# A change to a kernel

A Trainium2 kernel in raw Bass. Each change is traced through the code before it is run; then its result is given, and at the end why.

## The inputs

From the reference program:

~~~python
D_MODEL = 1024
BATCH = 1
SEQ = 512
DEPTH = 1
N_META = 16
CHUNK = 128
ROPE_BASE = 10000.0
EPS = 1e-6
MLA_HEADS = 8
MLA_Q_LORA = 384
MLA_KV_LORA = 256
MLA_NOPE = 64
MLA_ROPE = 32
MLA_V = 64
MLA_QK = MLA_NOPE + MLA_ROPE
RET_HEADS = 8
RET_DK = 64
RET_DV = 128
PEER_HEADS = 8
PEER_NKEYS = 128
PEER_EXPERTS = PEER_NKEYS * PEER_NKEYS
PEER_DQ = 128
PEER_TOPK = 16
PEER_BLOCK = 256
IN_SIZES = (MLA_Q_LORA, MLA_KV_LORA, MLA_ROPE, RET_HEADS * RET_DK, RET_HEADS * RET_DK,
            RET_HEADS * RET_DV, RET_HEADS * RET_DV, D_MODEL, D_MODEL)
IN_WIDTH = sum(IN_SIZES)
POOL_WINDOWS = (2, 4, 8, 16)
POOL_GROUPS = len(POOL_WINDOWS)
POOL_WIDTH = D_MODEL // 2
POOL_GW = POOL_WIDTH // POOL_GROUPS
N_HEADS = 16
HEAD_DIM = 64
N_KV_GROUPS = 2
HPG = N_HEADS // N_KV_GROUPS
NSA_WIDTH = N_HEADS * HEAD_DIM
KV_WIDTH = N_KV_GROUPS * HEAD_DIM
CMP_LEN = 32
CMP_STRIDE = 16
CMP_HIDDEN = 256
SEL_BLOCK = 64
N_SEL = 16
WINDOW = 512
Q_BLOCK = 64
SEL_BONUS = 1e4
NEG_INF = -1e30
def setup_inputs(seed=0):
    out = dict(first_inputs(seed))
    for name, value in second_inputs(seed + 1).items():
        if name != "x":
            out[name + "_2"] = value
    return out
def setup_inputs(seed=0):
    import zlib
    import numpy as np
    out = dict(_drawn_inputs(seed))
    spreads = {}
    factors = {'g_q_lora': 7.112,
     'g_kv_lora': 6.195,
     'g_qk_q': 7.521,
     'g_qk_k': 6.839,
     'g_ret_gn': 24.659,
     'pe_k_2': 57.013,
     'pe_v_2': 36.078,
     'g_ffn': 7.332,
     'norm_mix_2': 7.263,
     'pool_scale_2': 4.249,
     'w_ck1_2': 5.246,
     'w_ck2_2': 5.031,
     'norm_mlp_2': 3.056}
    for name, (base, spread) in spreads.items():
        noise = np.random.default_rng([zlib.crc32(name.encode()), seed]).standard_normal(out[name].shape)
        drawn = base * np.exp(spread * noise) if base else spread * noise
        out[name] = __import__('jax').numpy.asarray(drawn.astype(out[name].dtype))
    for name, factor in factors.items():
        out[name] = (out[name] * factor).astype(out[name].dtype)
    return out
~~~

## The kernel

This version passes the check below. Parts that the changes do not touch are left out, as marked.

~~~python
from contextlib import ExitStack
import numpy as np
import concourse.bass as bass
from concourse import mybir
F32 = mybir.dt.float32
U32 = mybir.dt.uint32
ALU = mybir.AluOpType
ACT = mybir.ActivationFunctionType
AX_X = mybir.AxisListType.X
P = 128
D = 1024
S = 512
NT = S // P
META = 16
L = META + S
KT = D // P
EPS = 1e-6
NEG = -1e30
LOWEST = -3.0e38
Q_LORA, KV_LORA, MH, NOPE, MROPE, MV = 384, 256, 8, 64, 32, 64
QK = NOPE + MROPE
RH, RDK, RDV = 8, 64, 128
PH, PK, TOPK = 8, 128, 16
PICKS = PH * TOPK
C_Q, C_KV, C_RQ, C_RK = 0, Q_LORA, Q_LORA + KV_LORA + MROPE, Q_LORA + KV_LORA + MROPE + RH * RDK
C_RV = C_RK + RH * RDK
# ... lines 27 to 32 stand in the diff
HPG = NH // NG
KVW = NG * HD
CMP_LEN, CMP_STRIDE, CMP_HID = 32, 16, 256
NCMP = S // CMP_STRIDE - CMP_LEN // CMP_STRIDE + 1
WINDOW, SEL_BLOCK, N_SEL = 512, 64, 16
D_FF = 4 * D
E_Q = POOL_W
E_KC = E_Q + NH * HD
E_KS = E_KC + 2 * KVW
E_GN = E_KS + 4 * KVW
E_GM = E_GN + 3 * NH
# ... lines 44 to 50 stand in the diff
PAD = 16
def constants():
    def rope(pos, half):
        inv = (10000.0 ** (-np.arange(half, dtype=np.float32) / half)).astype(np.float32)
        ang = (np.asarray(pos, np.float32)[:, None] * inv[None]).astype(np.float32)
        return np.stack([np.cos(ang), np.sin(ang)], 1).astype(np.float32)
    def tiles(a, tiles_with_meta):
        out = np.zeros((P, NT + tiles_with_meta) + a.shape[1:], np.float32)
        if tiles_with_meta:
            out[:META, 0] = a[:META]
            a = a[META:]
        out[:, tiles_with_meta:] = a.reshape((NT, P) + a.shape[1:]).swapaxes(0, 1)
        return out
    r = np.arange(P)
    gamma = 1.0 - 2.0 ** (-5.0 - np.arange(RH))
    steps = np.arange(L)[None, :] - r[:, None]
    decay = np.where(steps[:, None] >= 0, gamma[None, :, None] ** np.maximum(steps, 0)[:, None] * RDK ** -0.5, 0.0)
    t = np.arange(S)
    ends = np.arange(NCMP) * CMP_STRIDE + CMP_LEN - 1
    seen = (ends[None] <= t[:, None]).astype(np.float32)
    counts = np.stack([1.0 / np.minimum(np.arange(PAD) + 1, w) for w in WINDOWS])
    c = {
        "identity": np.eye(P),
        "rope_mla": tiles(rope(np.arange(L), MROPE // 2), 1),
        "rope_ret": tiles(rope(np.arange(L), RDK // 2), 1),
        "rope_nsa": tiles(rope(t, HD // 2), 0),
        "rope_cmp": rope(ends, HD // 2),
        "decay": decay,
        "causal": np.where(r[None, :] <= r[:, None], 0.0, NEG),
        "cmp_bias": tiles(np.where(seen > 0, 0.0, NEG), 0),
        "cmp_seen": tiles(seen, 0),
        "inv_count": np.broadcast_to(counts[None], (P,) + counts.shape),
        "iota": np.broadcast_to(np.arange(TOPK)[None], (P, TOPK)),
    }
    return {k: np.ascontiguousarray(v, dtype=np.float32) for k, v in c.items()}
class Core:
    def __init__(self, nc):
        self.nc = nc
        self.w = self.picks = self.psum = self.h = self.identity = self.gain = self.semaphore = None
class Item:
    def __init__(self, q, keys, columns, biases, blocks, seen, gates, out, add):
        self.q, self.keys, self.columns, self.biases = q, keys, columns, biases
        self.blocks, self.seen, self.gates, self.out, self.add = blocks, seen, gates, out, add
def linker(eng, sem):
    count = [0]
    def link(ins):
        count[0] += 1
        ins.then_inc(sem, 1)
        eng.wait_ge(sem, count[0])
    return link
def weight_plan(a):
    def cols(w, c0, n, kt=KT, k0=0):
        return w.rearrange("(k p) n -> p k n", p=P)[:, k0:k0 + kt, c0:c0 + n]
    plan = [("cq", cols(a["w_in"], C_Q, Q_LORA), NT), ("ckv", cols(a["w_in"], C_KV, KV_LORA + MROPE), NT + 1)]
    plan += [(("uq", b), cols(a["w_uq"], 384 * b, 384, 3), NT) for b in range(2)]
    plan += [(("ukv", b), cols(a["w_ukv"], 512 * b, 512, 2), NT + 1) for b in range(2)]
# ... lines 107 to 121 stand in the diff
        second += [(("q", b), cols(a["w_in2"], E_Q + 512 * b, 512), n) for b in range(2)]
        second += [("kcvc", a["w_kcvc"].rearrange("(k p) n -> p k n", p=P), 4), ("kv", cols(a["w_in2"], E_KS, 512), n),
                   ("gn", cols(a["w_in2"], E_GN, 3 * NH), n)]
        second += [("ck1", a["w_ck1"], 2), ("cv1", a["w_cv1"], 2)]
        for b in range(2):
            second += [(("ga", b), cols(a["w_in2"], E_GM + 512 * b, 512), 4), (("yp", b), cols(a["w_proj_pool"], 512 * b, 512, 4), 4),
                       (("gb", b), cols(a["w_in2"], E_GM + D + 512 * b, 512), 4), (("yn", b), cols(a["w_proj_nsa"], 512 * b, 512), 4)]
        second += [(("out", b), cols(a["w_out"], 512 * b, 512), n) for b in range(2)]
        second += [(("ff1", b), cols(a["w_ff1"], 512 * b, 512), 4) for b in range(D_FF // 512)]
        second += [(("ff2", b, k), cols(a["w_ff2"], 512 * b, 512, KT, KT * k), n) for b in range(2) for k in range(4)]
        plan += [((name, half), view, products) for name, view, products in second]
    return plan
class Weights:
    def __init__(self, nc, ctx, plan):
        self.nc, self.plan = nc, plan
        self.ring = ctx.enter_context(nc.sbuf_tensor("weight_ring", [P, RING, SLAB], F32))
        self.landed = [ctx.enter_context(nc.semaphore(f"slab_landed{r}")) for r in range(RING)]
        self.products_done = ctx.enter_context(nc.semaphore("products_done"))
        self.number = {name: i for i, (name, _, _) in enumerate(plan)}
        self.products = [0]
        for _, _, n in plan:
            self.products.append(self.products[-1] + n)
        self.loaded = 0
    def view(self, name):
        i = self.number[name]
        _, kt, n = self.plan[i][1].shape
        return self.ring[:, i % RING, 0:kt * n].rearrange("p (k n) -> p k n", k=kt)
    def load_through(self, sp, name):
        last = -1 if name is None else self.number[name]
        while self.loaded < min(last + 1 + RING, len(self.plan)):
            i = self.loaded
            if i >= RING:
                sp.wait_ge(self.products_done, self.products[i - RING + 1])
            sp.dma_start(self.view(self.plan[i][0]), self.plan[i][1]).then_inc(self.landed[i % RING], 16)
            self.loaded += 1
    def arrived(self, pe, name):
        i = self.number[name]
        pe.wait_ge(self.landed[i % RING], 16 * (i // RING + 1))
    def product(self, name, j):
        return self.products[self.number[name]] + j + 1
class Picks:
    def __init__(self, g, ctx, peer_u, peer_v, expert, gates, shares):
        nc, self.g = g.nc, g
        sb = lambda name, shape: ctx.enter_context(nc.sbuf_tensor(f"picks_{name}", shape, F32))
        self.expert, self.gates, self.x, self.shares = expert, gates, None, shares
        self.rows = sb("rows", [P, GATHERS, D])
        self.product = sb("product", [P, D])
        self.dots, self.active, self.weight = (sb(x, [P, PICKS]) for x in ("dots", "active", "weight"))
        self.landed = [ctx.enter_context(nc.semaphore(f"picks_landed{r}")) for r in range(GATHERS)]
        self.rows_used = ctx.enter_context(nc.semaphore("picks_rows_used"))
        self.steps = [(t, table, k) for t in range(NT) for table in (peer_u, peer_v) for k in range(PICKS)]
        self.peer_u = peer_u
        self.issued = self.used = self.first = self.last = 0
        self.turn = self.turns = 0
        self.weights = 0
        self.active_ready = ctx.enter_context(nc.semaphore("picks_active_ready"))
        self.weight_ready = ctx.enter_context(nc.semaphore("picks_weight_ready"))
    def share(self, tag, turns):
        self.first, self.last = self.last, self.last + self.shares.get(tag, 0)
        self.turn, self.turns = 0, turns
    def issue(self, pool):
        if self.last == self.first:
            return
        while self.issued < min(self.last + GATHERS, len(self.steps)):
            n = self.issued
            t, table, k = self.steps[n]
            if n >= GATHERS:
                pool.wait_ge(self.rows_used, n - GATHERS + 1)
            pool.indirect_dma_start(
                out=self.rows[:, n % GATHERS, :], out_offset=None, in_=table,
                in_offset=bass.IndirectOffsetOnAxis(ap=self.expert[:, t, k:k + 1], axis=0),
            ).then_inc(self.landed[n % GATHERS], 16)
            self.issued += 1
    def after(self, turn):
        return self.first + (self.last - self.first) * min(turn, self.turns) // self.turns
    def activate(self, act, turn=None):
        for t in range(NT):
            dots_end = (2 * t + 1) * PICKS
            if (turn is None and self.last == dots_end) or (
                    turn is not None and self.after(turn - 1) < dots_end <= self.after(turn)):
                act.wait_ge(self.rows_used, dots_end)
                self.g.nc.scalar.activation(self.active[:], self.dots[:], ACT.Gelu).then_inc(self.active_ready, 1)
    def make_weights(self, dve, t):
        dve.wait_ge(self.active_ready, t + 1)
        if t:
            dve.wait_ge(self.rows_used, 2 * t * PICKS)
        self.g.nc.vector.tensor_tensor(self.weight[:], self.active[:], self.gates[:, t, :],
                                       ALU.mult).then_inc(self.weight_ready, 1)
        dve.wait_ge(self.weight_ready, t + 1)
        self.weights = t + 1
    def use(self, dve):
        nc = self.g.nc
        self.turn += 1
        while self.used < self.after(self.turn):
            n = self.used
            t, table, k = self.steps[n]
            if table is not self.peer_u and self.weights == t:
                self.make_weights(dve, t)
            row = self.rows[:, n % GATHERS, :]
            dve.wait_ge(self.landed[n % GATHERS], 16 * (n // GATHERS + 1))
            if n:
                dve.wait_ge(self.rows_used, n)
            if table is self.peer_u:
                ins = nc.vector.tensor_tensor_reduce(out=self.product[:], in0=row, in1=self.x[t], scale=1.0, scalar=0.0,
                                                     op0=ALU.mult, op1=ALU.add, accum_out=self.dots[:, k:k + 1])
            else:
                h = self.g.h[:, t, :]
                ins = nc.vector.scalar_tensor_tensor(out=h, in0=row, scalar=self.weight[:, k:k + 1], in1=h, op0=ALU.mult,
                                                     op1=ALU.add)
            ins.then_inc(self.rows_used, 1)
            self.used += 1
def row_tile(t):
    return (META, slice(0, META)) if t == 0 else (P, slice(META + P * (t - 1), META + P * t))
def evacuations(owners, n):
    return owners[:n + 1].count(owners[n])
def token_major(g, name, t, xT, columns, rows):
    w = g.w.view(name)
    return (name, t, rows, w.shape[2], [(xT[:, k, columns], w[:, k, :]) for k in range(w.shape[1])])
def feature_major(g, name, j, xT, columns):
    w = g.w.view(name)
    return (name, j, P, columns.stop - columns.start,
            [(w[:, k, P * j:P * j + P], xT[:, k, columns]) for k in range(w.shape[1])])
def multiply(g, pe, products, owners, drained):
    for n, (name, j, rows, cols, pairs) in enumerate(products):
        if j == 0:
            g.w.arrived(pe, name)
        if n >= BANKS:
            pe.wait_ge(drained[owners[n - BANKS]], evacuations(owners, n - BANKS))
        for k, (lhsT, rhs) in enumerate(pairs):
            mm = g.nc.tensor.matmul(g.psum[0:rows, n % BANKS, 0:cols], lhsT, rhs, start=(k == 0),
                                    stop=(k == len(pairs) - 1))
        mm.then_inc(g.w.products_done, 1)
def product_stage(g, tag, products, outputs, last_slab, functions=None, ropes=None, loads=()):
    nc = g.nc
    functions = functions or [None] * len(products)
    owners = ["act" if functions[n] or ropes or n % 2 else "dve" for n in range(len(products))]
    with ExitStack() as ctx:
        drained = {e: g.semaphore(f"{tag}_drained_{e}") for e in ("act", "dve")}
        s_link, s_loaded = g.semaphore(f"{tag}_link"), g.semaphore(f"{tag}_loaded")
        if ropes:
            width = max(int(np.prod(src.shape[1:])) for _, (_, src, _) in ropes)
            tmp = [ctx.enter_context(nc.sbuf_tensor(f"{tag}_tmp{i}", [P, width], F32)) for i in range(2)]
# ... lines 264 to 284 left out
        def _(act):
            for n, (name, j, _, _, _) in enumerate(products):
# ... lines 287 to 292 left out
        def _(dve):
            for n, (name, j, _, _, _) in enumerate(products):
# ... lines 295 to 304 left out
def residual_stage(g, tag, names, xT, tiles, last_slab):
    nc = g.nc
    n_tiles = tiles[1] - tiles[0]
    products = [token_major(g, names[b], t, xT, slice(P * t, P * t + P), P) for b in range(2) for t in range(n_tiles)]
    with ExitStack() as ctx:
        drained = {"dve": g.semaphore(f"{tag}_drained")}
        g.picks.share(tag, len(products))
        block = ctx.enter_context(nc.Block())
        @block.gpsimd
        def _(pool):
            g.picks.issue(pool)
        @block.sync
        def _(sp):
            g.w.load_through(sp, last_slab)
        @block.tensor
        def _(pe):
            multiply(g, pe, products, ["dve"] * len(products), drained)
        @block.vector
        def _(dve):
            for n, (name, t, rows, cols, _) in enumerate(products):
                b = n // n_tiles
                h = g.h[:, tiles[0] + t, 512 * b:512 * b + 512]
                g.picks.use(dve)
                dve.wait_ge(g.w.products_done, g.w.product(name, t))
                nc.vector.tensor_tensor(h, h, g.psum[:, n % BANKS, :], ALU.add).then_inc(drained["dve"], 1)
def norm_stage(g, tag, sources, width, outT=None, gain_columns=None, token_out=None, gain_rows=None, loads=None,
# ... lines 331 to 333 left out
    with ExitStack() as ctx:
# ... lines 335 to 361 left out
        def _(act):
# ... lines 363 to 365 left out
            for t, (src, rows, _) in enumerate(sources):
# ... lines 367 to 384 left out
        def _(dve):
# ... lines 386 to 391 left out
            for t, (src, rows, _) in enumerate(sources):
# ... lines 393 to 405 left out
        if outT is not None:
            @block.tensor
            def _(pe):
                for t, (_, rows, _) in enumerate(sources):
# ... lines 410 to 416 left out
def turn_stage(g, tag, sources, rows_out, scale=1.0):
    nc = g.nc
    with ExitStack() as ctx:
# ... lines 420 to 429 left out
        def _(pe):
            for n, (blocks, rows, _) in enumerate(sources):
                if n >= BANKS:
                    pe.wait_ge(s_drained[n % 2], (n - BANKS) // 2 + 1)
                for c, src in enumerate(blocks):
# ... lines 435 to 438 left out
        def _(act):
            for n, (blocks, rows, dst) in enumerate(sources):
# ... lines 441 to 444 left out
        def _(dve):
            for n, (blocks, rows, dst) in enumerate(sources):
# ... lines 447 to 452 left out
    rows, heads, _, half = shape
# ... lines 454 to 476 left out
def mla_qk_stage(g, q, k, k_pe, q_gain, k_gain, rope_table, hnT, gateT, last_slab):
    nc = g.nc
    products = [feature_major(g, ("rg", b), j, hnT, slice(META, L)) for b in range(2) for j in range(4)]
    assert len(products) <= BANKS
    with ExitStack() as ctx:
# ... lines 482 to 504 left out
        def _(act):
            act.wait_ge(s_mean, 1)
            nc.scalar.activation(root[:], mean[:], ACT.Sqrt).then_inc(s_root, 1)
            for i, (name, j, _, _, _) in enumerate(products):
# ... lines 509 to 511 left out
        def _(dve):
            link = linker(dve, s_link)
            link(nc.vector.memset(sums[:], 1.0))
            for i, (x, roped, _, _) in enumerate(units):
# ... lines 516 to 522 left out
            for i, (x, roped, gain, t) in enumerate(units):
# ... lines 524 to 530 left out
def attention_stage(g, tag, items, head_dim, group, buffers=None):
# ... lines 532 to 535 left out
    lag, late = (2, 3) if depth == 4 else (1, 2)
# ... lines 537 to 539 left out
    with ExitStack() as ctx:
# ... lines 541 to 566 left out
        def _(pe):
            for i in range(n_items + late):
# ... lines 569 to 578 left out
                if i >= late:
                    j, it = i - late, items[i - late]
# ... lines 581 to 583 left out
                    for m, (_, keys, v) in enumerate(it.blocks):
# ... lines 585 to 587 left out
                if lag <= i < n_items + lag:
# ... lines 589 to 596 left out
                    for m, (col, keys, _) in enumerate(it.blocks):
# ... lines 598 to 600 left out
        def _(act):
            for i in range(n_items + lag):
# ... lines 603 to 609 left out
                if i >= lag:
# ... lines 611 to 615 left out
                    full = [m for m, b in enumerate(blocks) if m < 4 and b[1] == P]
                    if full:
                        ins = nc.scalar.copy(probsT[:, j % 2, 0:P * len(full)], g.psum[:, 4 + j % 2, 0:P * len(full)])
                    for m, (_, keys, _) in enumerate(blocks):
# ... lines 620 to 624 left out
        def _(dve):
            link = linker(dve, s_link)
            for i in range(n_items + late + 1):
# ... lines 628 to 638 left out
                if i >= late + 1:
                    j, it = i - late - 1, items[i - late - 1]
# ... lines 641 to 659 left out
def retention_stage(g, rqT, rkT, rv, decay, y, decayed, last_slab):
    nc = g.nc
    n_m = NT + 1
    with ExitStack() as ctx:
# ... lines 664 to 670 left out
        def _(pe):
            for h in range(RH + 1):
                if h < RH:
                    part = slice(RDK * (h % 2), RDK * (h % 2) + RDK)
# ... lines 675 to 759 left out
def merge_stage(g, tag, half, names, gate_input, gate_columns, inputs, mergedT):
    nc = g.nc
    gate_a, prod_a, gate_b, prod_b = names
    products, owners = [], []
    width = gate_columns.stop - gate_columns.start
    for b in range(2):
        for gate, prod, (x, columns) in ((gate_a, prod_a, inputs[0]), (gate_b, prod_b, inputs[1])):
            products += [feature_major(g, ((gate, b), half), j, gate_input, gate_columns) for j in range(4)]
            products += [feature_major(g, ((prod, b), half), j, x, columns) for j in range(4)]
            owners += ["act"] * 4 + ["dve"] * 4
    with ExitStack() as ctx:
# ... lines 771 to 786 left out
        def _(act):
            done = 0
            for n, (name, j, _, _, _) in enumerate(products):
# ... lines 790 to 798 left out
        def _(dve):
            done = 0
            for n, (name, j, _, _, _) in enumerate(products):
# ... lines 802 to 804 left out
                out = mergedT[:, 4 * (n // 16) + j, :]
# ... lines 806 to 814 left out
def peer_select_stage(g, tag, t, columns, pqT, keysT, iota, expert, gates):
    nc = g.nc
    with ExitStack() as ctx:
        sb = lambda name, shape, dt=F32: ctx.enter_context(nc.sbuf_tensor(f"{tag}_{name}", shape, dt))
        sem = lambda name: g.semaphore(f"{tag}_{name}")
        scratch = sb("scratch", [P, 2 * PH * PK])
        rest = scratch[:].rearrange("p (n k) -> p n k", n=2 * PH)
        best = sb("best", [P, PH, 2, TOPK])
        at = sb("at", [P, PH, 2, TOPK], U32)
        at_f = sb("at_f", [P, PH, 2, TOPK])
        cand = sb("cand", [P, PH, TOPK, TOPK])
        cand_rest = scratch[:].rearrange("p (h k) -> p h k", h=PH)
        top, pick = sb("top", [P, PH, TOPK]), sb("pick", [P, PH, TOPK], U32)
        part, part_f = sb("part", [P, 2, PH, TOPK], U32), sb("part_f", [P, 2, PH, TOPK])
        equal = scratch[:].rearrange("p (h a b) -> p h a b", h=PH, a=TOPK)
        number = sb("number", [P, 2, PH, TOPK])
        over, weight = sb("over", [P, PH, TOPK]), sb("weight", [P, PH, TOPK])
        total, inverse = sb("total", [P, PH]), sb("inverse", [P, PH])
        s_scores, s_over, s_exp, s_link = (sem(x) for x in ("scores", "over_ready", "exp", "link"))
        g.picks.share(tag, 4 * 3 * PH)
# ... lines 835 to 842 left out
        def _(pe):
            for h in range(PH):
                for half in range(2):
                    rows = slice(64 * half, 64 * half + 64)
                    mm = nc.tensor.matmul(scores(2 * h + half), pqT[rows, h, columns], keysT[rows, :],
# ... lines 848 to 854 left out
        def _(dve):
# ... lines 856 to 875 left out
            top16([(best[:, h, half, :], at[:, h, half, :], scores(2 * h + half), rest[:, 2 * h + half, :])
                   for h in range(PH) for half in range(2)])
            nc.vector.tensor_copy(at_f[:], at[:])
            link(nc.vector.tensor_tensor(cand[:], best[:, :, 0, :].unsqueeze(3).to_broadcast([P, PH, TOPK, TOPK]),
                                         best[:, :, 1, :].unsqueeze(2).to_broadcast([P, PH, TOPK, TOPK]), ALU.add))
            top16([(top[:, h, :], pick[:, h, :], cand[:, h].rearrange("p a b -> p (a b)"), cand_rest[:, h, :])
                   for h in range(PH)])
            nc.vector.tensor_tensor(over[:], top[:], top[:, :, 0:1].to_broadcast([P, PH, TOPK]),
# ... lines 884 to 887 left out
            for half in range(2):
                shape = [P, PH, TOPK, TOPK]
# ... lines 890 to 900 left out
            link(nc.vector.tensor_tensor(gates[:, t, :].rearrange("p (h k) -> p h k", h=PH), weight[:],
                                         inverse[:].unsqueeze(2).to_broadcast([P, PH, TOPK]), ALU.mult))
# ... lines 903 to 911 left out
def compress_input_stage(g, tag, h2T, half, pe_table, kc, last_slab):
    nc = g.nc
    first, last = (P * t // CMP_STRIDE for t in HALVES[half])
    name = ("kcvc", half)
    products = [feature_major(g, name, j, h2T, slice(0, CMP_STRIDE * (last - first))) for j in range(4)]
    with ExitStack() as ctx:
# ... lines 918 to 930 left out
        def _(dve):
            for j in range(4):
                dve.wait_ge(g.w.products_done, g.w.product(name, j))
                for part in range(2):
                    rows = slice(HD * part, HD * part + HD)
                    n0, n1 = max(first - part, 0), min(last - part, NCMP)
# ... lines 937 to 943 left out
def compress_stage(g, tag, half, n, kc, w2, rope_cmp, k_cmpT, v_cmp, last_slab):
    nc = g.nc
    with ExitStack() as ctx:
# ... lines 947 to 962 left out
        def _(pe):
            for x, name in enumerate((("ck1", half), ("cv1", half))):
                g.w.arrived(pe, name)
                w1 = g.w.view(name)
# ... lines 967 to 986 left out
        def _(act):
            for x, name in enumerate((("ck1", half), ("cv1", half))):
# ... lines 989 to 993 left out
        def _(dve):
# ... lines 995 to 998 left out
            view = lambda x: x[:].rearrange("p (h a b) -> p h a b", h=NG, a=2)
            rope(nc, link, view(k_roped), view(k_tok), rope_cmp, tmp)
# ... lines 1001 to 1011 left out
    width = hi - lo
# ... lines 1013 to 1058 left out
def mlp_up_stage(g, tag, half, h2T, aT, last_slab):
    nc = g.nc
    n_slabs = D_FF // 512
    width = P * (HALVES[half][1] - HALVES[half][0])
    products = [feature_major(g, (("ff1", b), half), j, h2T, slice(0, width)) for b in range(n_slabs) for j in range(4)]
    with ExitStack() as ctx:
# ... lines 1065 to 1079 left out
        def _(act):
            for n, (name, j, _, _, _) in enumerate(products):
# ... lines 1082 to 1092 left out
def mlp_down_stage(g, tag, half, aT, last_slab):
    nc = g.nc
    groups = D_FF // P // KT
    first, last = HALVES[half]
    n_tiles = last - first
    with ExitStack() as ctx:
# ... lines 1099 to 1108 left out
        def _(pe):
            for b in range(2):
                for k in range(groups):
                    name = (("ff2", b, k), half)
                    g.w.arrived(pe, name)
                    w = g.w.view(name)
# ... lines 1115 to 1137 left out
def build(nc, a):
    with ExitStack() as whole:
        g = Core(nc)
        alloc = lambda ctx, name, shape, dt=F32: ctx.enter_context(nc.sbuf_tensor(name, shape, dt))
# ... lines 1142 to 1163 left out
        expert, gates = alloc(whole, "expert", [P, NT, PICKS], U32), alloc(whole, "gates_sb", [P, NT, PICKS])
        late_x = alloc(whole, "xn_late", [P, 2, D])
        g.picks = Picks(g, whole, a["peer_u"], a["peer_v"], expert, gates, SHARES)
# ... lines 1167 to 1171 left out
        with ExitStack() as first:
            hnT = alloc(first, "hnT", [P, KT, L])
# ... lines 1174 to 1176 left out
            with ExitStack() as s:
# ... lines 1178 to 1181 left out
                norm_stage(g, "n1", sources, D, outT=hnT, gain_columns=g.gain["g_mix"], loads=loads)
            with ExitStack() as mla:
# ... lines 1184 to 1186 left out
                with ExitStack() as s:
# ... lines 1188 to 1194 left out
                    with ExitStack() as lat:
                        cq, cqT = lend(ynT, [P, NT, Q_LORA]), lend(ynT, [P, 3, S], NT * Q_LORA)
                        ckvT = lend(g.picks.rows, [P, 2, L], (2 * NT + 1) * MH * QK)
                        products = [token_major(g, "cq", t, hnT, row_tile(t + 1)[1], P) for t in range(NT)]
                        outputs = [cq[:, t, :] for t in range(NT)]
                        for t in range(NT + 1):
                            rows, columns = row_tile(t)
                            products.append(token_major(g, "ckv", t, hnT, columns, rows))
                            outputs.append(ckv[0:rows, t, :])
                        product_stage(g, "lat", products, outputs, "ckv")
                        norm_stage(g, "nq", [(cq[:, t, :], P, slice(P * t, P * t + P)) for t in range(NT)], Q_LORA,
                                   outT=cqT, gain_columns=g.gain["g_q_lora"])
                        norm_stage(g, "nkv", [(ckv[0:row_tile(t)[0], t, 0:KV_LORA],) + row_tile(t) for t in range(NT + 1)],
                                   KV_LORA, outT=ckvT, gain_columns=g.gain["g_kv_lora"])
                        products, outputs = [], []
                        for b in range(2):
                            for t in range(NT):
                                products.append(token_major(g, ("uq", b), t, cqT, slice(P * t, P * t + P), P))
                                outputs.append(q[:, t, 384 * b:384 * b + 384])
                        for b in range(2):
                            for t in range(NT + 1):
                                rows, columns = row_tile(t)
                                products.append(token_major(g, ("ukv", b), t, ckvT, columns, rows))
                                heads = slice(4 * b, 4 * b + 4)
                                keys = k_heads[0:rows, t, :].rearrange("p (h d) -> p h d", h=MH)[:, heads, 0:NOPE]
                                vals = v[0:rows, t, :].rearrange("p (h d) -> p h d", h=MH)[:, heads, :]
                                outputs.append([(keys, lambda x: x.rearrange("p (h d) -> p h d", h=4)[:, :, 0:NOPE]),
                                                (vals, lambda x: x.rearrange("p (h d) -> p h d", h=4)[:, :, NOPE:])])
                        product_stage(g, "up", products, outputs, ("ukv", 1), loads=tables)
                    mla_qk_stage(g, q, k_heads, ckv[:, :, KV_LORA:], q_gain, k_gain, table, hnT, ynT, ("rg", 1))
                    sources = []
                    for t in range(NT):
                        for h0 in (0, 4):
                            sources.append(([q[:, t, QK * h:QK * h + QK] for h in range(h0, h0 + 4)], P,
                                            qT[:, h0:h0 + 4, P * t:P * t + P]))
                    turn_stage(g, "tq", sources, QK, scale=QK ** -0.5)
                    sources = []
                    for t in range(NT + 1):
                        rows, columns = row_tile(t)
                        for h0 in (0, 4):
                            sources.append(([k_heads[0:rows, t, QK * h:QK * h + QK] for h in range(h0, h0 + 4)], rows,
                                            kT[:, h0:h0 + 4, columns]))
                    turn_stage(g, "tk", sources, QK)
                items = []
                for t in range(NT):
                    for h in range(MH):
                        lo = 512 - P * (t + 1)
                        vh = v[:, :, MV * h:MV * h + MV]
                        items.append(Item(
                            q=qT[:, h, P * t:P * t + P], columns=(lo, 512 + META),
                            keys=[(kT[:, h, META:META + P * (t + 1)], lo), (kT[:, h, 0:META], 512)],
                            biases=[(causal[:], 512 - P)], seen=None, gates=None, add=False,
                            blocks=[(lo + P * m, P, vh[:, m + 1, :]) for m in range(t + 1)] + [(512, META, vh[0:META, 0, :])],
                            out=o_tok[:, t, MV * h:MV * h + MV]))
                attention_stage(g, "ma", items, MV, 2, (lend(g.picks.rows, [P, 2, S + META]),
                                                        lend(g.picks.rows, [P, 2, 5 * P], 2 * (S + META))))
            clear_semaphores()
            with ExitStack() as ret:
                rqT, rkT = lend(late_x, [P, RH // 2, S]), alloc(ret, "rkT", [P, RH // 2, L])
                rv = alloc(ret, "rv", [P, NT + 1, RH * RDV])
                rq, rk = lend(g.picks.rows, [P, NT, RH * RDK]), lend(g.picks.rows, [P, NT + 1, RH * RDK], NT * RH * RDK)
                decay = alloc(ret, "decay_sb", [P, RH, L])
                products, outputs, ropes = [], [], []
                for name, dst, c0 in (("rq", rq, 0), ("rk", rk, 0), (("rv", 0), rv, 0), (("rv", 1), rv, 512)):
                    for t in range(NT if name == "rq" else NT + 1):
                        i = t + 1 if name == "rq" else t
                        rows, columns = row_tile(i)
                        products.append(token_major(g, name, t, hnT, columns, rows))
                        outputs.append(dst[0:rows, t, c0:c0 + 512])
                        if name in ("rq", "rk"):
                            view = dst[0:rows, t, :].rearrange("p (h a b) -> p h a b", h=RH, a=2)
                            ropes.append((len(products) - 1, (view, view, ret_table[0:rows, i, :, :])))
                product_stage(g, "rp", products, outputs, ("rv", 1), ropes=ropes, loads=[(decay[:], a["decay"])])
                sources = [([rq[:, t, P * c:P * c + P] for c in range(4)], P, rqT[:, :, P * t:P * t + P])
                           for t in range(NT)]
                for t in range(NT + 1):
                    rows, columns = row_tile(t)
                    sources.append(([rk[0:rows, t, P * c:P * c + P] for c in range(4)], rows, rkT[:, :, columns]))
                turn_stage(g, "tr", sources, P)
                y = lend(g.picks.rows, [P, RH, NT * RDV])
                retention_stage(g, rqT, rkT, rv, decay, y, lend(g.picks.rows, [P, 2, RET_WIDTH], RH * NT * RDV), ("rv", 1))
                group_norm_stage(g, y, g.gain["g_ret_gn"], ynT)
            g_ffn = alloc(first, "g_ffn_sb", [P, D])
            keysT, iota = alloc(first, "keysT_sb", [P, PK]), alloc(first, "iota_sb", [P, TOPK])
# ... lines 1279 to 1311 stand in the diff
            kT, kv = alloc(second, "nsa_kT", [HD, 4, S]), alloc(second, "nsa_kv", [P, NT, 512])
            kc = alloc(second, "kc", [P, 2, NG, S])
            k_cmpT, v_cmp = alloc(second, "k_cmpT", [HD, NG, NCMP]), alloc(second, "v_cmp", [NCMP, NG * HD])
            pe_table = alloc(second, "pe_sb", [P, 2, CMP_STRIDE])
            w_pool, w2 = alloc(second, "w_pool_sb", [P, 4, P]), alloc(second, "w2_sb", [P, 2, 2, HD])
            table = alloc(second, "rope_nsa_sb", [P, NT, 2, HD // 2])
            table_cmp = alloc(second, "rope_cmp_sb", [NCMP, 2, HD // 2])
            causal, inv_count = alloc(second, "causal2_sb", [P, P]), alloc(second, "inv_count_sb", [P, 4, PAD])
            bias, seen = alloc(second, "cmp_bias_sb", [P, NT, NCMP]), alloc(second, "cmp_seen_sb", [P, NT, NCMP])
            load_stage(g, "nsa", [(pe_table[:], a["pe_table"]), (w2[:, 0], a["w_ck2"].rearrange("(j p) d -> p j d", p=P)),
                                  (w2[:, 1], a["w_cv2"].rearrange("(j p) d -> p j d", p=P)), (table[:], a["rope_nsa"]),
                                  (table_cmp[:], a["rope_cmp"]), (w_pool[:], a["w_pool"].rearrange("g c d -> c g d")),
                                  (causal[:], a["causal"]), (inv_count[:], a["inv_count"]), (bias[:], a["cmp_bias"]), (seen[:], a["cmp_seen"])])
            assert S // SEL_BLOCK <= N_SEL and WINDOW >= S
            for half, (first_tile, last_tile) in enumerate(HALVES):
                clear_semaphores()
                tiles = range(first_tile, last_tile)
                lo, hi = P * first_tile, P * last_tile
                width = hi - lo
                local = lambda t: slice(P * (t - first_tile), P * (t - first_tile) + P)
                tag = lambda name: f"{name}_{half}"
                with ExitStack() as mixer:
                    h2T, ypT = alloc(mixer, tag("h2T"), [P, KT, width]), alloc(mixer, tag("ypT"), [P, 4, width])
                    o = alloc(mixer, tag("nsa_o"), [P, len(tiles), NH * HD])
                    norm_stage(g, tag("n2"), [(g.h[:, t, :], P, local(t)) for t in tiles], D, outT=h2T,
                               gain_columns=g.gain["norm_mix"])
                    product_stage(g, tag("u"), [feature_major(g, ("u", half), j, h2T, slice(0, width)) for j in range(4)],
                                  [uT[:, j, PAD + lo:PAD + hi] for j in range(4)], ("u", half))
                    pool_stage(g, tag("pool"), uT, (lo, hi), inv_count, w_pool, g.gain["pool_scale"], ypT)
                    with ExitStack() as nsa:
                        qT = alloc(nsa, tag("nsa_qT"), [HD, NH, width])
                        branch_gates = alloc(nsa, tag("branch_gates"), [P, len(tiles), 3 * NH])
                        with ExitStack() as s:
                            q = alloc(s, tag("nsa_q"), [P, len(tiles), NH * HD])
                            products, outputs = [], []
                            for b in range(2):
                                for t in tiles:
                                    products.append(token_major(g, (("q", b), half), t - first_tile, h2T, local(t), P))
                                    outputs.append(q[:, t - first_tile, 512 * b:512 * b + 512])
                            product_stage(g, tag("nq2"), products, outputs, (("q", 1), half))
                            compress_input_stage(g, tag("kc"), h2T, half, pe_table, kc, ("kcvc", half))
                            products, outputs = [], []
                            for t in tiles:
                                products.append(token_major(g, ("kv", half), t - first_tile, h2T, local(t), P))
                                outputs.append(kv[:, t, :])
                            for t in tiles:
                                products.append(token_major(g, ("gn", half), t - first_tile, h2T, local(t), P))
                                outputs.append(branch_gates[:, t - first_tile, :])
                            product_stage(g, tag("nkv2"), products, outputs, ("gn", half),
                                          functions=[None] * len(tiles) + [ACT.Sigmoid] * len(tiles))
                            n_blocks = (hi - CMP_LEN) // CMP_STRIDE + 1
                            compress_stage(g, tag("cmp"), half, n_blocks, kc, w2, table_cmp[0:n_blocks],
                                           k_cmpT[:, :, 0:n_blocks], v_cmp[0:n_blocks, :], ("cv1", half))
                            jobs = []
                            for t in tiles:
                                view = q[:, t - first_tile, :].rearrange("p (h a b) -> p h a b", h=NH, a=2)
                                jobs.append((view, view, table[:, t, :, :]))
                                for c0 in (0, 2 * KVW):
                                    view = kv[:, t, c0:c0 + KVW].rearrange("p (h a b) -> p h a b", h=NG, a=2)
                                    jobs.append((view, view, table[:, t, :, :]))
                            rope_stage(g, tag("nr"), jobs, NH * HD)
                            sources = []
                            for t in tiles:
                                for h0 in range(0, NH, 4):
                                    sources.append(([q[:, t - first_tile, HD * h:HD * h + HD] for h in range(h0, h0 + 4)], P,
                                                    qT[:, h0:h0 + 4, local(t)]))
                            turn_stage(g, tag("tq2"), sources, HD, scale=HD ** -0.5)
                            turn_stage(g, tag("tk2"), [([kv[:, t, c:c + HD] for c in (0, HD, 2 * KVW, 2 * KVW + HD)], P,
                                                        kT[:, :, P * t:P * t + P]) for t in tiles], HD)
                        items = []
                        for t in tiles:
                            for h in range(NH):
                                grp = h // HPG
                                common = dict(q=qT[:, h, local(t)], out=o[:, t - first_tile, HD * h:HD * h + HD])
                                gates3 = branch_gates[:, t - first_tile, 3 * h:3 * h + 3]
                                items.append(Item(
# ... lines 1388 to 1400 left out
                    turn_stage(g, tag("to2"), [([o[:, t - first_tile, P * c:P * c + P] for c in range(c0, c0 + 4)], P,
                                                oT[:, c0:c0 + 4, local(t)]) for t in tiles for c0 in (0, 4)], P)
                    mergedT = alloc(mixer, tag("mergedT2"), [P, KT, width])
                    merge_stage(g, tag("m2"), half, ("ga", "yp", "gb", "yn"), h2T, slice(0, width),
                                ((ypT, slice(0, width)), (oT, slice(0, width))), mergedT)
                    residual_stage(g, tag("out"), [(("out", 0), half), (("out", 1), half)], mergedT, (first_tile, last_tile),
# ... lines 1407 to 1450 left out
    data = arrays(inputs)
# ... lines 1452 to 1457 left out
~~~

## The check

Each version is built for the chip and then run in the instruction-level simulator with its race detector on. The run must end, and the outputs must be finite and agree with the reference within bounds. A version can fail by a data race, a semaphore race, a deadlock, NaN or inf, wrong values, a read of memory that it has not written, or a refusal by the build. The simulator fills memory that was never written with NaN and refuses most reads of bytes that still belong to an earlier tile.

## Change 1, to the kernel above

~~~diff
--- before.py
+++ after.py
@@ -27,6 +27,7 @@
 C_RG = C_RV + RH * RDV
 C_ZA = C_RG + RH * RDV
 C_ZR = C_ZA + D
+STARTS = ((0, 1), (1, NT))
 HALVES = ((0, NT // 2), (NT // 2, NT))
 POOL_W, WINDOWS = 512, (2, 4, 8, 16)
 NH, HD, NG = 16, 64, 2
@@ -44,7 +45,7 @@
 RING = 3
 SLAB = KT * 512
 BANKS = 8
-SHARES = {"sel1": 128, "to_1": 2, "m1_1": 74, "mix_1": 20, "np_1": 12, "pq_1": 20, "sel2": 128, "sel3": 128,
+SHARES = {"to_1": 2, "m1_1": 126, "mix_1": 36, "np_1": 12, "pq_1": 30, "sel1": 50, "sel2": 128, "sel3": 128,
           "n2_0": 9, "u_0": 12, "pool_0": 10, "nq2_0": 20, "kc_0": 14, "nkv2_0": 16, "cmp_0": 26, "nr_0": 12, "tq2_0": 4,
           "tk2_0": 2, "na_0": 225, "to2_0": 4, "m2_0": 50, "out_0": 16, "n3_0": 4, "ff1_0": 42, "ff2_0": 46}
 GATHERS = 8
@@ -107,15 +108,15 @@
     plan += [(("rg", b), cols(a["w_in"], C_RG + 512 * b, 512), 4) for b in range(2)]
     plan += [("rq", cols(a["w_in"], C_RQ, 512), NT), ("rk", cols(a["w_in"], C_RK, 512), NT + 1)]
     plan += [(("rv", b), cols(a["w_in"], C_RV + 512 * b, 512), NT + 1) for b in range(2)]
-    for half in range(len(HALVES)):
-        n = HALVES[half][1] - HALVES[half][0]
+    for run in range(len(STARTS)):
+        n = STARTS[run][1] - STARTS[run][0]
         late = []
         for b in range(2):
             late += [(("za", b), cols(a["w_in"], C_ZA + 512 * b, 512), 4), (("ya", b), cols(a["w_mla_out"], 512 * b, 512, 4), 4),
                      (("zr", b), cols(a["w_in"], C_ZR + 512 * b, 512), 4), (("yr", b), cols(a["w_ret_out"], 512 * b, 512), 4)]
         late += [(("mix", b), cols(a["w_mix_out"], 512 * b, 512), n) for b in range(2)]
         late += [(("pq", b), cols(a["w_peer_q"], 512 * b, 512), 4) for b in range(2)]
-        plan += [((name, half), view, products) for name, view, products in late]
+        plan += [((name, run), view, products) for name, view, products in late]
     for half in range(len(HALVES)):
         n = HALVES[half][1] - HALVES[half][0]
         second = [("u", cols(a["w_in2"], 0, 512), 4)]
@@ -1279,33 +1280,33 @@
             early_x = alloc(first, "xn_early", [P, 2, D])
             g.picks.x = [early_x[:, 0, :], early_x[:, 1, :], late_x[:, 0, :], late_x[:, 1, :]]
             load_stage(g, "peer", [(g_ffn[:], a["g_ffn"].partition_broadcast(P)), (keysT[:], a["keysT"]), (iota[:], a["iota"])])
-            for half, (first_tile, last_tile) in enumerate(HALVES):
+            for run, (first_tile, last_tile) in enumerate(STARTS):
                 clear_semaphores()
                 tiles = range(first_tile, last_tile)
                 width = P * len(tiles)
                 local = lambda t: slice(P * (t - first_tile), P * (t - first_tile) + P)
-                tag = lambda name: f"{name}_{half}"
+                tag = lambda name: f"{name}_{run}"
                 whole_range = slice(P * first_tile, P * last_tile)
                 with ExitStack() as s:
                     oT, mergedT = alloc(s, tag("oT"), [P, 4, width]), alloc(s, tag("mergedT"), [P, KT, width])
                     turn_stage(g, tag("to"), [([o_tok[:, t, P * c:P * c + P] for c in range(4)], P, oT[:, :, local(t)])
                                               for t in tiles], P)
-                    merge_stage(g, tag("m1"), half, ("za", "ya", "zr", "yr"), hnT,
+                    merge_stage(g, tag("m1"), run, ("za", "ya", "zr", "yr"), hnT,
                                 slice(META + P * first_tile, META + P * last_tile),
                                 ((oT, slice(0, width)), (ynT, whole_range)), mergedT)
-                    residual_stage(g, tag("mix"), [(("mix", 0), half), (("mix", 1), half)], mergedT, (first_tile, last_tile),
-                                   (("mix", 1), half))
+                    residual_stage(g, tag("mix"), [(("mix", 0), run), (("mix", 1), run)], mergedT, (first_tile, last_tile),
+                                   (("mix", 1), run))
                 with ExitStack() as s:
                     pqT = alloc(s, tag("pqT"), [P, PH, width])
                     with ExitStack() as n:
                         xnT = alloc(n, tag("xnT"), [P, KT, width])
                         norm_stage(g, tag("np"), [(g.h[:, t, :], P, local(t)) for t in tiles], D, outT=xnT,
                                    token_out=g.picks.x[first_tile:last_tile], gain_rows=g_ffn[:])
-                        products = [feature_major(g, (("pq", b), half), j, xnT, slice(0, width)) for b in range(2) for j in range(4)]
-                        product_stage(g, tag("pq"), products, [pqT[:, h, :] for h in range(PH)], (("pq", 1), half))
+                        products = [feature_major(g, (("pq", b), run), j, xnT, slice(0, width)) for b in range(2) for j in range(4)]
+                        product_stage(g, tag("pq"), products, [pqT[:, h, :] for h in range(PH)], (("pq", 1), run))
                     for t in tiles:
                         peer_select_stage(g, f"sel{t}", t, local(t), pqT, keysT, iota[:], expert, gates)
-                        if t in (1, 2):
+                        if t == 2:
                             picks_weight_stage(g)
         with ExitStack() as second:
             uT = alloc(second, "uT", [P, 4, PAD + S])
~~~

### Trace

1. The hunks in order.
 - `STARTS = ((0, 1), (1, NT))` is new: run 0 has tile 0, run 1 has tiles 1 to 3.
 - `SHARES`: `sel1` goes from 128 to 50 and is listed after `pq_1`; `m1_1` 74 to 126, `mix_1` 20 to 36, `pq_1` 20 to 30.
 - `weight_plan`: the late weights are planned per run, with `n` = 1 or 3 products for `mix`.
 - `build`: the loop runs over `STARTS`; `oT`, `mergedT`, `pqT` and `xnT` get width 128 or 384; names and weight keys carry `run`.
 - `picks_weight_stage(g)` runs only at `t == 2`.

2. Do the weight keys and counts match? The plan names `(("mix", b), run)` with `n` products, and `residual_stage` makes `n_tiles` = 1 or 3 per `b`. `merge_stage` makes four feature-major products per slab, as planned, with 128 or 384 columns. A 384-column fp32 output is 1536 bytes, inside one 2 KiB PSUM bank, the limit the Trainium skill's PSUM page gives for one matmul. The names agree.

3. Do the tile slices agree? `g.picks.x[0:1]` in run 0 is `early_x[:, 0, :]`; `g.picks.x[1:4]` in run 1 is the other three. `ynT` is sliced by `whole_range` 128 to 512 and `hnT` from 144 to 528, all inside L = 528. Space: `oT` and `mergedT` grow by 4 and 8 times 128 fp32, 6144 bytes per partition; `pqT` and `xnT` grow by 4096 bytes each. The total cannot be formed from the printed lines.

4. The pick schedule. `steps` gives tile 0 dots at 0 to 127, tile 0 rows of `peer_v` at 128 to 255, tile 1 dots at 256 to 383. Stage order in run 0 uses suffix `_0` for `to`, `m1`, `mix`, `np`, `pq`, which have no share, and `sel0` has none. Run 1: `to_1` ends at 2, `m1_1` at 128, `mix_1` at 164, `np_1` at 176, `pq_1` at 206, `sel1` at 256, `sel2` at 384, `sel3` at 512. The sum of the first six is 256, as before.

5. Who activates the tile 0 dots now that `picks_weight_stage` is gone for `t == 1`? The end, 128, falls on the last turn of `m1_1`. `activate` accepts a turn with `self.after(turn - 1) < dots_end <= self.after(turn)`. In the passing code tile 3's dots end at 896: `tk2_0` ends at 637, `na_0` at 862, `to2_0` at 866, `m2_0` at 916. So `merge_stage` must already activate by turn. Whether its ScalarE loop covers the final turn, after its last gate, is in left-out lines (771 to 798). If it does, the first `make_weights` in `mix_1` finds `active_ready` at 1. This stays undecided.

6. Do the accumulations collide with the residual? In `mix_1` the picks write `g.h[:, 0, :]` and the residual writes tiles 1 to 3, both from VectorE. Different bytes; that closes.

7. Who writes the indices each gather reads? `issue` runs `while self.issued < min(self.last + GATHERS, len(self.steps))`, so it goes eight steps past the stage's share. In `to_1` it goes to 10, in `m1_1` to 136, in `pq_1` to 214: all tile 0, whose `expert[:, 0, :]` was written in `sel0`. In `sel1`, `last` = 256, so it goes to 264. Steps 256 to 263 are `(1, peer_u, 0..7)` and read `self.expert[:, 1, k:k + 1]`, which `sel1` itself produces.

8. Was this so earlier? Before, `sel1` ended at 128 and read ahead to 136, still tile 0; the look-ahead to 264 occurred in `pq_1`'s old place, after which stage order is `sel1` before `to_1`, so tile 1's indices existed. `sel2` to 392 reads tile 1, and `sel3` to 520 reads tile 2, written in `sel2`. Only the new `sel1` reads the tile it is choosing.

9. Does a wait hold the gather back? The only one printed in `issue` is `pool.wait_ge(self.rows_used, n - GATHERS + 1)`; for n = 256 it asks 249. `sel1` has 4 * 3 * 8 = 96 turns, `after(turn)` = 206 + 50 * turn // 96. First turn: 206. Turn 48: 231. Turn 83: 249. Turn 96: 256. So gather 256 is released once turn 83's picks are done; gather 263 asks 256, met at turn 96.
 The stage's 24 lists (16, then 8) at four turns each make those 96 turns, apparently inside `top16`, whose body is left out. The expert numbers need `pick`, the output of the second `top16`, then the `equal` and `number` work. So `expert[:, 1, :]` cannot be written before all lists are done, later than turn 83. The `pool` body of the stage is left out too, but `sel2` and `sel3` each consume 128 picks with eight rows in flight, so `issue` must run alongside `use` and cannot wait for the expert write.

10. What does the gather read? `expert` is allocated in `whole`; the printed lines show no write of tile 1 before `sel1`, and no `lend` names it. The NaN fill taken as a U32 row number lies far above the 16384 rows of `peer_u`. The DVE still has 13 turns plus the 2048-element `equal` operations before the write, several microseconds, while the DMA page of the Trainium skill gives about 1 µs to first byte on the GPSIMD path. So the read meets memory before the write; the later DVE write is also unordered with it.

11. Weighing. Space and the last-turn activation depend on left-out lines. The look-ahead from 256 to 263 is settled by printed arithmetic: `sel1` gathers with tile 1's indices before they exist. It is a race in form, but what is met first is the read of never-written indices, giving rows out of bounds. The forecast is a failure on that read.

Verdict before the run: it reads memory that it has not written, or goes out of bounds (chance of passing: 6 in 100).

### Result

The version read memory that it had not written, or went out of bounds.

~~~text
RuntimeError: Attempt to read data for sbuf tensor expert (id: 10) accessed memory that's uninitialized
~~~

## Trying a fix

Step 7 found it: the message names `expert`, and `sel1` with 50 picks looks ahead to gathers 256 to 263 on tile 1. The new order of the stages, with `sel1` after `pq_1`, set it off. `sel1` must end at 248 and `sel2` must still end at 384, where tile 1 activates.

~~~diff
--- before.py
+++ after.py
@@ -46,5 +46,5 @@
 SLAB = KT * 512
 BANKS = 8
-SHARES = {"to_1": 2, "m1_1": 126, "mix_1": 36, "np_1": 12, "pq_1": 30, "sel1": 50, "sel2": 128, "sel3": 128,
+SHARES = {"to_1": 2, "m1_1": 126, "mix_1": 36, "np_1": 12, "pq_1": 30, "sel1": 42, "sel2": 136, "sel3": 128,
           "n2_0": 9, "u_0": 12, "pool_0": 10, "nq2_0": 20, "kc_0": 14, "nkv2_0": 16, "cmp_0": 26, "nr_0": 12, "tq2_0": 4,
           "tk2_0": 2, "na_0": 225, "to2_0": 4, "m2_0": 50, "out_0": 16, "n3_0": 4, "ff1_0": 42, "ff2_0": 46}
~~~

With `sel1` at 42, `issue` stops at 256, all tile 0. `sel2` takes 136, ends at 384 and reads ahead to 392, still tile 1, whose indices are then written; later ends stay put. Gather 256 needed `rows_used` 249, past tile 0's `make_weights`, so the last-turn activation in `m1_1` evidently ran. `sel2` now finishes eight tile 0 rows, with weights already made. A later fault in left-out code remains possible but unlikely. Chance of passing: 88 in 100.

The patched version passed the check.

The run confirms, in the simulator and not on a chip, that moving eight picks from `sel1` to `sel2` cures the fault: `sel1` reads ahead only to 256. Given up are those eight picks in `sel1`. That `sel2` "must still end at 384" rests on left-out callers of `activate`. `sel1` need not end at exactly 248: any earlier end, with `sel2` making up the rest, also keeps its look-ahead in tile 0. The printed wait on `rows_used` orders the write of `expert` in `sel1` before the tile 1 gathers in `sel2`: gather 256 asks 249, which the VectorE use of step 248 gives, issued in `sel2` after that write; the end of the stage, in left-out lines, stands between them too. The bound in `issue` still knows nothing of indices, so another share can repeat the slip.

## Why change 1 failed

The rule comes from the code: a gather may read a tile's indices only after that tile's selection has written them. In the first kernel, `sel1` ended at 128 and looked ahead to 136, still tile 0. On a chip the failing version's gather could fetch rows by leftover bytes, giving wrong dots or an invalid address, which the Trainium skill's page on hangs links to aborts.

The trace in hindsight. Step 7 decided it, with step 8 on the old order and step 9 on the wait; their arithmetic holds. Step 9 inferred the 24 lists and the concurrent `issue` from left-out bodies, and step 10's time estimate is a guess; the message confirms only an unwritten read of `expert`. The result does not establish step 11's rows out of bounds. The patched version keeps the space growth of step 3 and the 126 picks of `m1_1` in step 5 and passed, so both doubts are closed for the simulator. The late unordered write in step 10 is the same fault, absent from the patched version.

To carry over. When a change moves prefetched work between stages, add the look-ahead to each stage's end and check that the indices for those extra steps were written in an earlier stage, or that the gather waits for their write; a wait on free slots does not order them where the use that frees the slot comes before that write.
